# A change to a kernel

A Trainium2 kernel in Tile. Each change is traced through the code before it is run; then its result is given, and at the end why.

## The inputs

From the reference program:

~~~python
D_MODEL = 1024
BATCH = 1
SEQ = 256
DEPTH = 2
HEAD_DIM = 64
N_Q_HEADS = 8
N_KV_HEADS = 2
GQA_GROUP = N_Q_HEADS // N_KV_HEADS
ATTN_WIDTH = N_Q_HEADS * HEAD_DIM
KV_WIDTH = N_KV_HEADS * HEAD_DIM
QKV_COLS = ATTN_WIDTH + 2 * KV_WIDTH
CONV_WIDTH = D_MODEL - ATTN_WIDTH
IN_COLS = QKV_COLS + 3 * CONV_WIDTH
D_FF = 2752
BLOCK = 128
WINDOW = 128
N_BUCKETS = 32
MAX_DISTANCE = 128
GRID_W = 64
ROPE_THETA = 10000.0
SHORT_K = 3
HYENA_EMB = 33
HYENA_FILTER_WIDTH = 64
HYENA_MIN_DECAY = math.log(1e-2) / 0.3
HYENA_MAX_DECAY = math.log(1e-2) / 1.5
EPS = 1e-6
NEG_INF = -1e30
N_EVEN = (DEPTH + 1) // 2
N_ODD = DEPTH // 2
DA_HEADS = 4
DA_HEAD_DIM = 64
DA_WIDTH = DA_HEADS * 2 * DA_HEAD_DIM
CONV_CH = 512
CONV_WIDTH_2 = 31
SB_HEADS = 8
SB_HEAD_DIM = 64
SB_WIDTH = SB_HEADS * SB_HEAD_DIM
N_BRANCH = 3
Q_BLOCK = 128
MAX_POS_OFFSET = 1024
NEG_INF_2 = -1e30
IN_SIZES = (DA_WIDTH, DA_WIDTH, DA_WIDTH, 2 * CONV_CH, SB_WIDTH, SB_WIDTH, SB_WIDTH, N_BRANCH * D_MODEL)
def setup_inputs(seed=0):
    out = dict(first_inputs(seed))
    for name, value in second_inputs(seed + 1).items():
        if name != "x":
            out[name + "_2"] = value
    return out
def setup_inputs(seed=0):
    import zlib
    import numpy as np
    out = dict(_drawn_inputs(seed))
    spreads = {}
    factors = {'a_qk_g': 8.0,
     'a_sink': 8.0,
     'b_conv_b': 5.237,
     'c_qk_g': 8.0,
     'd_conv_b': 2.849,
     'd_f_b1': 3.05,
     'd_f_b2': 3.098,
     'd_f_b3': 3.26,
     'd_f_freq': 4.104,
     'norm_mix_g_2': 6.403,
     'qn_g_2': 8.0,
     'kn_g_2': 8.0,
     'lam_q1_2': 5.177,
     'lam_k1_2': 7.996,
     'lam_q2_2': 4.604,
     'lam_k2_2': 8.0,
     'subln_g_2': 6.625,
     'b_dw_2': 5.596,
     'conv_ln_g_2': 8.0,
     'conv_ln_b_2': 8.0,
     'b_proj_b_2': 6.734}
    for name, (base, spread) in spreads.items():
        noise = np.random.default_rng([zlib.crc32(name.encode()), seed]).standard_normal(out[name].shape)
        drawn = base * np.exp(spread * noise) if base else spread * noise
        out[name] = __import__('jax').numpy.asarray(drawn.astype(out[name].dtype))
    for name, factor in factors.items():
        out[name] = (out[name] * factor).astype(out[name].dtype)
    return out
~~~

## The kernel

This version passes the check below. Parts that the changes do not touch are left out, as marked.

~~~python
import itertools
import math
from contextlib import ExitStack, contextmanager
import numpy as np
import concourse.bass as bass
import concourse.tile as tile
from concourse import mybir
F32 = mybir.dt.float32
F32R = mybir.dt.float32r
BF = mybir.dt.bfloat16
I32 = mybir.dt.int32
AF = mybir.ActivationFunctionType
ALU = mybir.AluOpType
AX = mybir.AxisListType
PSUM = bass.MemoryType.PSUM
DRAM = bass.MemoryType.DRAM
P = 128
S = 256
D = 1024
EPS = 1e-6
NEG = -1e30
NRAW = 4
NHL = 3
OFF = 2000
OFFN = 5000
OFFT = 3000
# ... lines 27 to 32 stand in the diff
    c = {}
    c["c_ident"] = np.eye(P, dtype=f)
    i = np.arange(P)
    c["c_trig"] = np.stack([
        np.where(i[None, :] < i[:, None], f(0), f(NEG)),
        np.where(i[None, :] > i[:, None], f(NEG), f(0)),
        (i[:, None] < i[None, :]).astype(f),
    ], axis=1).astype(f)
    rel = np.arange(511) - 255
    n = np.abs(rel)
    edges = [8, 12, 16, 23, 32, 46, 64, 91]
    b = np.where(n < 8, n, 7 + sum((n >= e).astype(int) for e in edges))
    b = b + np.where(rel > 0, 16, 0)
    oh = np.zeros((32, 512), f)
    ok = n <= 128
    oh[b[ok], np.arange(511)[ok]] = 1.0
    c["c_t5"] = oh
    mk = np.zeros((1, 512), f)
    mk[0, :511][~ok] = NEG
    c["c_t5m"] = mk
    inv = 10000.0 ** (-np.arange(0, 32, 2, dtype=np.float64) / 32)
    t = np.arange(S)
    ang = np.concatenate([(t // 64)[:, None] * inv, (t % 64)[:, None] * inv], axis=1)
    c["c_ax"] = np.stack([np.cos(ang), np.sin(ang)], axis=1).astype(f)
    c["c_inv"] = (10000.0 ** (-np.arange(0, 64, 2, dtype=np.float64) / 64)).astype(f)[None]
    L = S
    tl = np.linspace(0.0, 1.0, L)[:, None]
    w = (2.0 * math.pi / L) * np.arange(L)[:, None]
    fr = np.linspace(1e-4, 15, 16)[None, :]
    c["c_hz"] = np.ascontiguousarray(
        np.concatenate([tl, np.cos(fr * w), -np.sin(fr * w)], axis=1).T).astype(f)
    deltas = np.abs(np.linspace(math.log(1e-2) / 0.3, math.log(1e-2) / 1.5, 512))
    dec = np.exp(-tl * deltas).astype(f)
    dec1 = dec.copy()
    dec1[0] = 0.0
    c["c_hd"] = np.stack([dec, dec1], axis=1)
# ... lines 69 to 74 left out
class Net:
    def __init__(self, tc, es, I, out):
        self.tc, self.nc, self.I, self.out = tc, tc.nc, I, out
        e = es.enter_context
        self.const = e(tc.tile_pool(name="const", bufs=1))
        self.wp = e(tc.tile_pool(name="wp", bufs=1))
        self.pp = e(tc.tile_pool(name="pp", bufs=1))
# ... lines 82 to 85 left out
        self.ph, self.bufs, self.late = None, {}, None
        self.yq, self.yn, self.ht, self.pc = {}, {}, {}, {}
        self.nrm, self.next = None, None
# ... lines 89 to 111 left out
    def t(self, tag, shape, dt=F32, name=None):
        name = name or tag
        if tag in self.side[1]:
            return self.side[0].tile(shape, dt, name=name, tag=tag, bufs=self.side[1][tag])
        if isinstance(self.bufs[tag], str):
            tag = self.bufs[tag]
        return self.ph.tile(shape, dt, name=name, tag=tag, bufs=self.bufs[tag])
    def raw(self, shape):
        return self.wp.tile(shape, F32, name="raw", tag="raw", bufs=NRAW)
    def whl(self, tag, shape, dt=F32R):
        return self.wp.tile(shape, dt, name=tag, tag=tag, bufs=NHL)
    def row4(self, tag, shape, dt=F32):
        return self.pp.tile(shape, dt, name=tag, tag=tag, bufs={"hh": 4, "y": 2, "gt": 1, "macc": 1}[tag])
    def sm(self, shape, dt=F32, name="sm"):
        return self.pp.tile(shape, dt, name=name, tag="sm", bufs=28)
    def vt(self, shape, name):
        return self.pp.tile(shape, F32, name=name, tag="v", bufs=2)
# ... lines 129 to 131 left out
        return self.pp.tile(shape, F32, name=name, tag="ns", bufs=8)
# ... lines 133 to 136 left out
    def fill(self):
        while self.fillers:
            try:
                next(self.fillers[0])
# ... lines 141 to 143 left out
    def pump(self):
# ... lines 145 to 147 left out
        if self.bg is not None:
            next(self.bg, None)
# ... lines 150 to 156 left out
    def wsplit(self, raw, shape, rows=P, tag=None):
# ... lines 158 to 161 left out
        with self.tc.high_priority(offset=OFF), ExitStack() as es:
# ... lines 163 to 165 left out
            self.split_into(raw, hi[:rows], lo[:rows], self.nc.gpsimd if self.fresh > 0 else None)
# ... lines 167 to 173 left out
    def rsqrt(self, v, tiles=None):
        nc = self.nc
        sh = list(v.shape)
        h, a, b = tiles or [self.sm(sh, name="rs") for _ in range(3)]
        hi = h.bitcast(I32)
        nc.vector.tensor_single_scalar(hi, v.bitcast(I32), 1, op=ALU.logical_shift_right)
# ... lines 180 to 197 left out
    def mod_unit(self, key, c):
        nc = self.nc
        cond, w, bias, kinds = self.mods[key]
        first = key == "a0" and c < 2
        cs = slice(c * D, c * D + D)
        wv = w.rearrange("(p k) n -> p k n", k=8)
        acc = self.row4("gt" if first and c == 0 else "macc", [P, D])
        def mac(raw, k):
            if k == 0:
                nc.vector.tensor_scalar(acc, raw, cond[:, 0:1], None, op0=ALU.mult)
            else:
                nc.vector.scalar_tensor_tensor(acc, raw, cond[:, k:k + 1], acc, op0=ALU.mult, op1=ALU.add)
        for k in range(8):
            late = "mraw" in self.bufs
            raw = self.t("mraw", [P, D]) if late else self.raw([P, D])
            nc.sync.dma_start(raw, wv[:, k, cs])
            self.flush()
            if late:
                self.late = lambda raw=raw, k=k: mac(raw, k)
            else:
                mac(raw, k)
# ... lines 219 to 223 left out
        if first:
# ... lines 225 to 261 left out
        nc, I = self.nc, self.I
# ... lines 263 to 280 left out
            for j in range(3):
                nc.sync.dma_start(cw[:, j, :].rearrange("p (q c) -> p q c", c=4),
                                  w[j:j + 1, :].rearrange("o (q p c) -> (o p) q c", p=P, c=4))
            cb = self.param(("cb", key), [P, nq * 4])
            nc.sync.dma_start(cb.rearrange("p (q c) -> p q c", c=4),
                              bias.rearrange("o (q p c) -> (o p) q c", p=P, c=4))
        yield
        for l in range(2):
            gb = self.param(("gb", l), [P, 2, 64])
            nc.sync.dma_start(gb[:, 0, :], I["qn_g_2"][l:l + 1].to_broadcast([P, 64]))
            nc.sync.dma_start(gb[:, 1, :], I["kn_g_2"][l:l + 1].to_broadcast([P, 64]))
            li = 0.8 - 0.6 * math.exp(-0.3 * l)
            gsub = self.param(("gsub", l), [P, 1], I["subln_g_2"][l:l + 1].rearrange("o p -> p o"))
            nc.vector.tensor_scalar(gsub, gsub, float(1.0 - li), None, op0=ALU.mult)
            cols = self.param(("cols", l), [P, 3, 4])
            for i, n in enumerate(("b_dw_2", "conv_ln_g_2", "conv_ln_b_2")):
                nc.sync.dma_start(cols[:, i, :], I[n][l:l + 1].rearrange("o (p c) -> (o p) c", c=4))
            self.param(("br", l), [P, 64], I["b_router_2"][l:l + 1].to_broadcast([P, 64]))
            v = self.t("s1", [P, 4, 64], name="lamv")
            for i, n in enumerate(("lam_q1_2", "lam_k1_2", "lam_q2_2", "lam_k2_2")):
                nc.sync.dma_start(v[:, i, :], I[n][l:l + 1].to_broadcast([P, 64]))
            s = self.sm([P, 2], name="lams")
            for i in range(2):
                nc.vector.tensor_tensor(v[:, 2 * i, :], v[:, 2 * i, :], v[:, 2 * i + 1, :], op=ALU.mult)
            nc.vector.tensor_reduce(s, v[:, 0::2, :], axis=AX.X, op=ALU.add)
            nc.scalar.activation(s, s, AF.Exp)
            o = self.param(("lam", l), [P, 1])
            nc.vector.scalar_tensor_tensor(o, s[:, 0:1], float(li), s[:, 1:2], op0=ALU.add, op1=ALU.subtract)
            yield
    def scale_shift(self, key, c):
        self.ensure(key, c + 1)
        sh, sc = self.mcol[key, c], self.mcol[key, c + 1]
        gs, gg = self.pp.tile([P, 8], F32, name="gs", tag="gs", bufs=2), self.pc["g", key, c]
        self.nc.vector.scalar_tensor_tensor(gs, sc, 1.0, gg, op0=ALU.add, op1=ALU.mult)
        return gs, sh
    def gate_row(self, src):
# ... lines 317 to 325 stand in the diff
        self.sq = nc.scalar.activation(y[:, cs], self.x[t][:, cs], AF.Square, accum_out=q[:, c:c + 1])
        if c == 0:
            nc.vector.tensor_scalar(q[:, 2:3], q[:, 0:1], 1.0 / D, EPS, op0=ALU.mult, op1=ALU.add)
    def norm_rows(self, t):
        nc = self.nc
        y, q = self.yq[t]
        with self.tc.high_priority(offset=OFFN + OFFT * t):
            v = q[:, 3:4]
            nc.vector.scalar_tensor_tensor(v, q[:, 1:2], 1.0 / D, q[:, 2:3], op0=ALU.mult, op1=ALU.add)
            s = self.ns([P, 2], "rn")
            h, a = s[:, 0:1], s[:, 1:2]
            nc.vector.tensor_single_scalar(h.bitcast(I32), v.bitcast(I32), 1, op=ALU.logical_shift_right)
            nc.vector.tensor_scalar(h.bitcast(I32), h.bitcast(I32), -1.0, float(0x5F3759DF), op0=ALU.mult, op1=ALU.add)
            for c in (3.0, 12.0, 768.0):
                nc.vector.scalar_tensor_tensor(a, h, v, h, op0=ALU.mult, op1=ALU.mult)
                nc.vector.scalar_tensor_tensor(h, a, c, h, op0=ALU.subtract, op1=ALU.mult)
            nc.vector.tensor_scalar(y[:, :P], self.ident, h, -1.0 / 8192, op0=ALU.mult, op1=ALU.mult)
        self.yn[t] = y, h
    def normed(self, t):
        if t not in self.yn:
            self.norm_rows(t)
        return self.yn[t]
    def modulated(self, t):
        if t in self.ht:
            return self.ht.pop(t)
        nc = self.nc
        y, _ = self.normed(t)
        (gs, sh), split = self.nrm
        v = self.vt([P, 8, P], "v")
        if split:
            a = self.row4("hh", [P, 8, P], F32R)
            b = self.row4("hh", [P, 8, P], F32R)
        with self.tc.high_priority(offset=OFFN):
            for g in range(2):
                pt = self.psum4("bg")
                for j in range(4):
                    nc.tensor.matmul(pt[:, j, :], self.x[t][:, g * 4 + j::8], y[:, :P], start=(j == 0), stop=(j == 3),
                                     skip_group_check=True)
                for j in range(4):
                    k = g * 4 + j
                    if j % 2:
                        nc.scalar.activation(v[:, k, :], pt[:, j, :], AF.Identity, scale=gs[:, k:k + 1], bias=sh[:, k:k + 1])
                    else:
                        nc.vector.tensor_scalar(v[:, k, :], pt[:, j, :], gs[:, k:k + 1], sh[:, k:k + 1],
# ... lines 370 to 374 left out
    def ahead_norm(self, t):
        if self.nrm is None:
            self.nrm = self.scale_shift(*self.next[0]), self.next[1]
        self.ht[t] = self.modulated(t)
# ... lines 379 to 387 left out
    def load4(self, wv, q, c0, N):
        raw = self.raw([P, 4, N])
        self.nc.sync.dma_start(raw, wv[:, q * 4:q * 4 + 4, c0:c0 + N])
        return raw
    def gemm(self, H, wv, K, c0, N, acc, first=True, last=True):
        nc = self.nc
        for q in range(K // 4):
            raw = self.ahead.pop(0) if self.ahead else self.load4(wv, q, c0, N)
            for h in range(2):
                w = self.wsplit(raw[:, 2 * h:2 * h + 2, :], [P, 2, N])
                for t in range(2):
                    for j in range(2):
                        k = q * 4 + h * 2 + j
                        self.mm3(acc[t][:, :N], H(k, t), (w[0][:, j, :], w[1][:, j, :]),
                                 first and k == 0, last and k == K - 1)
# ... lines 403 to 407 left out
    def resid(self, t, c, acc, gate, mul):
# ... lines 409 to 411 left out
        with self.tc.high_priority(offset=OFFN + OFFT * t):
            nc.vector.scalar_tensor_tensor(tmp, acc, mul, gate[:, cs], op0=ALU.mult, op1=ALU.mult)
            nc.vector.tensor_tensor(self.x[t][:, cs], self.x[t][:, cs], tmp, op=ALU.add)
            self.ssq_half(t, c)
    def last_gemm(self, units, gate, extra, mul=1.0):
# ... lines 417 to 420 left out
        for i, (mk, a) in enumerate(units):
# ... lines 422 to 425 left out
            if i < n - NHL - extra:
# ... lines 427 to 431 left out
        for t in range(2):
            for c in range(2):
                for i, w, a in tail:
                    self.mm3(acc[t][c], a(t), w(c), i == 0, i == n - 1)
                self.resid(t, c, acc[t][c], gate, mul)
            if t == 0:
                self.wait = self.sq
            self.ahead_norm(t)
    def k_units(self, w, H, sizes, tag, extra):
# ... lines 441 to 443 left out
        def mk(i):
            def f():
                q, j = divmod(i, 2)
                if j == 0:
                    raw = hold[q] = self.raw([P, 2, D])
                    w(raw, q)
# ... lines 450 to 476 left out
    def ffn(self, w1, w3, w2, norm, gate_fn, first):
        nc = self.nc
        bufs = dict(b4=3, s1=7, s2=4) if first else dict(mraw=6)
        with self.phase(G=24, sl=4, rt2=2, **bufs):
            H = self.begin(*norm)
            if first:
                self.more_mods()
                self.bg = self.setup()
            w1v = w1.rearrange("(p k) n -> p k n", k=8)
            w3v = w3.rearrange("(p k) n -> p k n", k=8)
            G = {}
            for n in range(6):
                if n < 5:
# ... lines 490 to 492 left out
                    N = 512
                else:
                    acc = [self.psum("mm") for _ in range(2)]
                    for q in range(2):
                        raw = self.raw([P, 4, 2, 192])
                        for m, wv in enumerate((w1v, w3v)):
                            nc.sync.dma_start(raw[:, :, m, :], wv[:, q * 4:q * 4 + 4, 2560:2752])
                        for h in range(2):
                            w = self.wsplit(raw[:, 2 * h:2 * h + 2], [P, 2, 2, 192])
# ... lines 502 to 507 left out
                    N = 192
# ... lines 509 to 511 left out
            if first:
                for _ in self.bg:
                    pass
                self.bg = None
            gate = gate_fn()
            def load(raw, q):
                if q < 10:
                    nc.sync.dma_start(raw, w2[q * 256:q * 256 + 256].rearrange("(k p) n -> p k n", p=P))
                else:
                    nc.sync.dma_start(raw[:, 0, :], w2[2560:2688])
                    nc.sync.dma_start(raw[:64, 1, :], w2[2688:2752])
            sizes = [P] * 21 + [64]
            XT = XTRA["ffn0" if first else "ffn"]
# ... lines 525 to 528 left out
            self.last_gemm(self.k_units(load, HG, sizes, *XT), gate, XT[1], 0.5)
# ... lines 530 to 552 left out
    def qkT(self, Q, K, gcol):
# ... lines 554 to 558 left out
        for t in range(2):
# ... lines 560 to 567 left out
            for g in range(2):
                gs = slice(g * 64, g * 64 + 64)
                if gcol is not None:
                    nc.vector.tensor_scalar(kz[g][gs, ts], pk[gs, :P], gcol[gs, 1:2], None, op0=ALU.mult)
                else:
                    nc.vector.tensor_copy(kz[g][gs, ts], pk[gs, :P])
# ... lines 574 to 624 left out
    def padded(self, src, pl, pr):
        nc = self.nc
        o = self.t("pad", [P, 4, pl + S + pr])
        nc.gpsimd.memset(o[:, :, 0:pl], 0.0)
        if pr:
            nc.gpsimd.memset(o[:, :, pl + S:pl + S + pr], 0.0)
# ... lines 631 to 653 left out
    def out_proj(self, w, parts, gate, xt):
        nc = self.nc
        wa = [w[0:512].rearrange("(k p) n -> p k n", p=P), w[512:1024].rearrange("(p k) n -> p k n", k=4)]
        def load(raw, q):
            i = 1 - q // 2
            nc.sync.dma_start(raw, wa[i][:, (q % 2) * 2:(q % 2) * 2 + 2, :])
# ... lines 660 to 662 left out
        self.last_gemm(self.k_units(load, H, [P] * 8, *xt), gate, xt[1])
    def t5_bias(self, table):
        nc, I = self.nc, self.I
# ... lines 666 to 692 left out
    def mixer_ab(self, w_in, w_out, norm, gate_fn):
        nc, I = self.nc, self.I
        with self.phase(G=6, b4=6, mraw=2, kz=2, e2=4, pad=1, B4=3, rt2=2):
            gcol, sink, cw, cb = (self.pc[k] for k in (("gcol",), ("sink",), ("cw", "ab"), ("cb", "ab")))
            H = self.begin(*norm)
# ... lines 698 to 728 left out
        nc, I = self.nc, self.I
# ... lines 730 to 807 left out
    def mixer_cd(self, w_in, w_out, norm, gate_fn):
        nc, I = self.nc, self.I
        with self.phase(G=4, b4=5, kz=2, e2=6, pad=2, B4=6, rt2="e2", w1=3, tab=1):
            ax = self.t("w1", [P, 2, 2, 32], name="ax")
# ... lines 812 to 820 left out
            H = self.begin(*norm)
# ... lines 822 to 824 left out
            for t in range(2):
                r = self.t("b4", [P, 640], name="rope")
                for i, (h0, nh) in enumerate(((0, 8), (8, 2))):
                    xv = T[t][:, h0 * 64:(h0 + nh) * 64].rearrange("p (h d e) -> p h d e", d=32, e=2)
                    rv = r[:, h0 * 64:(h0 + nh) * 64].rearrange("p (h e d) -> p h e d", d=32, e=2)
                    for e, op in ((0, ALU.subtract), (1, ALU.add)):
                        tmp = self.t("w1", [P, 8, 32], name="rtmp")
# ... lines 832 to 873 left out
            for c in range(4):
# ... lines 875 to 881 left out
                y = self.t("w1", [P, S], name="yc")
# ... lines 883 to 887 left out
    def setup2(self):
        nc, I = self.nc, self.I
# ... lines 890 to 898 left out
        pi = self.sm([P, 2], I32, name="posi")
# ... lines 900 to 912 left out
        nc.vector.tensor_single_scalar(a.bitcast(I32), r.bitcast(I32), 0x7FFFFFFF, op=ALU.bitwise_and)
# ... lines 914 to 921 left out
        nc, I = self.nc, self.I
# ... lines 923 to 972 left out
        nc, I = self.nc, self.I
# ... lines 974 to 1034 left out
        nc, I = self.nc, self.I
# ... lines 1036 to 1053 left out
    def dwconv(self, u, cw, cols):
        nc = self.nc
        o = self.t("B4", [P, 4, S], name="dw")
# ... lines 1057 to 1159 left out
    def mixer2(self, l, norm, gate_fn):
        nc, I = self.nc, self.I
        with self.phase(G=5, mraw=2, b4=6, b2=5, rt2="b2"):
            es = self.open_side(B4=2, pad=1, b3=1, e2=4, cw=1, tap=1)
            H = self.begin(*norm)
# ... lines 1165 to 1175 left out
            self.ring = self.open_side(ring=3)
# ... lines 1177 to 1184 left out
            mh = [self.row4("hh", [P, 8, P], F32R) for _ in range(4)]
            bb = self.row4("gt", [P, D])
            nc.sync.dma_start(bb, I["b_proj_b_2"][l:l + 1].to_broadcast([P, D]))
            pr = {0: (ya, I["w_proj_a_2"][l].rearrange("(k p) n -> p k n", p=P)),
                  1: (yb, I["w_proj_b_2"][l].rearrange("(p k) n -> p k n", k=4)),
                  2: (yc, I["w_proj_c_2"][l].rearrange("(k p) n -> p k n", p=P))}
            for n, i in enumerate((0, 2, 1)):
                G = gates(i)
                (h, lo), w = pr[i]
# ... lines 1194 to 1212 left out
            gate = gate_fn()
            w = I["w_out_2"][l].rearrange("(k p) n -> p k n", p=P)
            def load(raw, q):
                nc.sync.dma_start(raw, w[:, 2 * q:2 * q + 2, :])
            xt = XTRA["mix2"]
            self.last_gemm(self.k_units(load, lambda k, t: (mh[2 * t][:, k, :], mh[2 * t + 1][:, k, :]), [P] * 8, *xt), gate, xt[1])
    def route(self, hT, l):
        nc, I = self.nc, self.I
# ... lines 1221 to 1261 left out
        pp = self.psum("bg")
# ... lines 1263 to 1268 left out
        pos1, posm = r2("pos1"), r2("posm")
        nc.vector.scalar_tensor_tensor(pos1, pp[:, :P].rearrange("p (t e) -> p t e", t=2), 1.0, sel,
                                       op0=ALU.add, op1=ALU.mult)
        nc.vector.tensor_scalar(posm, pos1, -1.0, None, op0=ALU.add)
        cnt = self.t("r", [P, 65], name="cnt")
        nc.vector.tensor_copy(cnt[:, :64], pp[:, 128:192])
        nc.vector.tensor_copy(cnt[:64, 64:65], pp[:64, 192:193])
        return tuple([a[:, t, :] for t in range(2)] for a in (pos1, posm, wt)) + (cnt,)
    def overflow_list(self, pos1, w, cnt):
# ... lines 1278 to 1281 left out
        for dst, t_, src in ((ovb, tmp, cnt[:32, :64]), (ovc[:, 0:1], ovc[:, 1:2], cnt[:64, 64:65])):
# ... lines 1283 to 1291 left out
        oq = self.t("w1", [32, 2, 64], name="oq")
# ... lines 1293 to 1299 left out
        ohT = self.t("w1", [64, 2, 32], name="ohT")
        nc.vector.tensor_copy(ohT, pt[:64, 0:2, :32])
        pt = self.psum4("bg")
        for t in range(2):
            nc.tensor.transpose(pt[:64, t, :], pos1[t], self.ident)
            nc.tensor.transpose(pt[:64, 2 + t, :], w[t], self.ident)
        pw = self.t("yy", [64, 4, P], name="pw")
        nc.vector.tensor_copy(pw, pt[:64])
        ps = self.psum("bg")
        first = True
        for t in range(2):
            nc.tensor.matmul(ps[:, t * 32:t * 32 + 32], pw[:, t, :], ohT[:, 0, :], start=first, stop=False,
                             skip_group_check=True)
            first = False
# ... lines 1314 to 1319 left out
        pov = self.t("r", [P, 2, 36], name="pov")
        wov = self.t("r", [P, 2, 36], name="wov")
        nc.vector.memset(pov, -1.0)
        nc.vector.memset(wov, 0.0)
        nc.vector.tensor_scalar(pov[:, :, :32], ps[:, 0:64].rearrange("p (t j) -> p t j", t=2), -1.0, None, op0=ALU.add)
        nc.vector.tensor_copy(wov[:, :, :32], ps[:, 64:128].rearrange("p (t j) -> p t j", t=2))
        el = self.t("r", [1, 40], I32, name="el")
        nc.vector.memset(el, 0)
        nc.vector.tensor_copy(el[:, :33], ps[0:1, 128:161])
        return pov, wov, el
    def swiglu_rows(self, ps):
        nc = self.nc
        sl = self.t("w1", [P, S], name="sl2")
        g = self.t("w1", [P, S], name="g2")
        nc.scalar.activation(sl, ps[:, :S], AF.Silu)
        nc.vector.tensor_tensor(g, ps[:, S:], sl, op=ALU.mult)
        return g
    def pair_in(self, xd, c0, W):
        nc = self.nc
        ps = self.psum("bg")
        for m in range(2):
            for k in range(8):
                for e in range(2):
                    nc.tensor.matmul(ps[e * 64:e * 64 + 64, m * S:m * S + S], xd(k, c0 + e * 64), W[e][m](k),
                                     start=(m == 0 and k == 0), stop=(k == 7), skip_group_check=True)
        return ps
    def pair_out(self, ps, W, Dw, cw, gate):
        nc = self.nc
        g = self.swiglu_rows(ps)
        pt = self.psum4("tr")
        for k in range(2):
            nc.tensor.transpose(pt[:, k, :], g[:, k::2], self.ident)
        for t in range(2):
            nc.tensor.transpose(pt[:, 2 + t, :], Dw[t][:, cw:cw + P], self.ident)
        gT = self.t("w1", [P, 2, P], name="gT")
        nc.scalar.activation(gT, pt[:, 0:2, :], AF.Copy)
        Sm = self.t("w1", [P, 2, P], F32R, name="Sm")
        ws = self.sm([P, 1], name="ws")
        nc.vector.tensor_scalar(Sm, pt[:, 2:4, :], 0.0, None, op0=ALU.is_gt)
        nc.vector.tensor_reduce(ws, pt[:, 2:4, :], axis=AX.XY, op=ALU.add)
        yh = self.t("yy", [P, D], F32R, name="yh")
        yl = self.t("yy", [P, D], F32R, name="yl")
        for c in range(2):
            cs = slice(c * 512, c * 512 + 512)
            py = self.psum("mm")
            for k in range(2):
                for e in range(2):
                    nc.tensor.matmul(py[e * 64:e * 64 + 64, :], gT[:, k, e * 64:e * 64 + 64], W[e][2](k)[:, cs],
                                     start=(k == 0), stop=(k == 1))
# ... lines 1369 to 1375 stand in the diff
            for c in range(2):
                cs = slice(c * 512, c * 512 + 512)
                ps = self.psum("mm")
                for i, (Sm, yh, yl) in enumerate(pairs):
                    nc.tensor.matmul(ps, Sm[:, t, :], yh[:, cs], start=(i == 0), stop=False)
                    nc.tensor.matmul(ps, Sm[:, t, :], yl[:, cs], start=False, stop=(i == n - 1))
# ... lines 1382 to 1390 stand in the diff
        nc.vector.tensor_tensor(self.x[t][:, cs], self.x[t][:, cs], ps, op=ALU.add)
    def load_w8(self, src, slot):
        nc = self.nc
        if slot in ("hl", "yy", "y", "v"):
            sh = [P, 4 * S]
            a = [self.whl(x, sh, F32) if slot == "hl" else self.t("yy", sh, name="ws") if slot == "yy" else
                 self.row4("y", sh) if slot == "y" else self.vt(sh, "vs") for x in ("whi", "wlo")]
            for i in range(2):
                nc.sync.dma_start(a[i], src[:, i, :])
            return a
        w = self.raw([P, 2, 4 * S]) if slot == "raw" else self.t("ring", [P, 2, 4 * S])
        nc.sync.dma_start(w, src)
        return [w[:, 0, :], w[:, 1, :]]
    def load_pair(self, l, experts, slots):
        out = [[], []]
        for n in ("w1_2", "w3_2", "w2_2"):
            w = self.I[n][l]
            for o, e in zip(out, experts):
                s = w[e:e + 1] if isinstance(e, int) else w[bass.ds(e, 1)]
                if n == "w2_2":
                    a = self.load_w8(s.rearrange("o (p k) n -> p (o k) n", k=2), next(slots))
                    o.append(lambda k, a=a: a[k])
                else:
                    a = self.load_w8(s.rearrange("o (p h k) n -> p (o h) (k n)", h=2, k=4), next(slots))
                    o.append(lambda k, a=a: a[k // 4][:, (k % 4) * S:(k % 4) * S + S])
        return out
    def shared_in(self, l, hT, SL):
        nc, I = self.nc, self.I
        sw, gT = [], self.pp.tile([P, 2, 2, P], F32, name="gTs", tag="wr", bufs=1)
        for n in ("ws1_2", "ws3_2"):
            sw.append(self.load_w8(I[n][l].rearrange("(p h k) n -> p h (k n)", h=2, k=4), next(SL)))
        acc = [self.psum("mm") for _ in range(2)]
        for t in range(2):
            for m in range(2):
                for k in range(8):
                    nc.tensor.matmul(acc[t][:, m * S:m * S + S], hT[t][:, k, :],
                                     sw[m][k // 4][:, (k % 4) * S:(k % 4) * S + S],
                                     start=(m == 0 and k == 0), stop=(k == 7), skip_group_check=True)
        for t in range(2):
            g = self.swiglu_rows(acc[t])
            pt = self.psum4("tr")
            for k in range(2):
# ... lines 1433 to 1440 stand in the diff
                py = self.psum("mm")
                for k in range(2):
                    self.nc.tensor.matmul(py, gT[:, t, k, :], w[k][:, cs], start=(k == 0), stop=(k == 1))
                self.add_gated(t, cs, py, gate)
    def overflow_dispatch(self, xo, Dw, pov, wov, hh, hl, gs, sh):
        nc = self.nc
        Dh = self.t("w1", [P, 2, 2, 64], F32R, name="Dho")
        for t in range(2):
            nc.vector.tensor_tensor(Dh[:, t], self.iota[:, None, :].to_broadcast([P, 2, 64]),
                                    pov[:, t, 0:2, None].to_broadcast([P, 2, 64]), op=ALU.is_equal)
            nc.vector.tensor_tensor(Dw[:, t], Dh[:, t].bitcast(F32),
                                    wov[:, t, 0:2, None].to_broadcast([P, 2, 64]), op=ALU.mult)
        for kk in range(2):
            ps = self.psum4("mm")
            for j in range(4):
                k = kk * 4 + j
                for t in range(2):
                    dv = Dh[:, t].rearrange("p e s -> p (e s)")
                    for i, h in enumerate((hh, hl)):
                        nc.tensor.matmul(ps[:, j, :], h[t][:, k, :], dv, start=(j == 0 and t == 0 and i == 0),
                                         stop=(t == 1 and i == 1), skip_group_check=True)
            for j in range(4):
                k = kk * 4 + j
                nc.scalar.activation(xo[:, k, :], ps[:, j, :], AF.Identity, scale=gs[:, k:k + 1], bias=sh[:, k:k + 1])
    def dispatch(self, h, posm, w, hh, hl, gs, sh):
        nc = self.nc
        Dh, Dw = [], []
        es = slice(h * 4, h * 4 + 4)
        for t in range(2):
            d = self.t("D2", [P, 4, 64], F32R, name="Dh")
            nc.vector.tensor_tensor(d, self.iota[:, None, :].to_broadcast([P, 4, 64]),
                                    posm[t][:, es, None].to_broadcast([P, 4, 64]), op=ALU.is_equal)
            dw = self.t("D2", [P, S], name="Dw")
            nc.vector.tensor_tensor(dw.rearrange("p (e s) -> p e s", e=4), d.bitcast(F32),
                                    w[t][:, es, None].to_broadcast([P, 4, 64]), op=ALU.mult)
            Dh.append(d)
            Dw.append(dw)
        xd = self.t("xd", [P, 8, S])
        for kk in range(4):
            ps = self.psum("mm")
            for j in range(2):
                k = kk * 2 + j
                for t in range(2):
                    for n, a in enumerate((hh, hl)):
                        nc.tensor.matmul(ps[:, j * S:j * S + S], a[t][:, k, :], Dh[t], start=(j + t + n == 0),
                                         stop=(t + n == 2), skip_group_check=True)
            for j in range(2):
                k = kk * 2 + j
                if j == 0:
                    nc.scalar.activation(xd[:, k, :], ps[:, :S], AF.Identity, scale=gs[:, k:k + 1], bias=sh[:, k:k + 1])
                else:
                    nc.vector.tensor_scalar(xd[:, k, :], ps[:, S:], gs[:, k:k + 1], sh[:, k:k + 1],
                                            op0=ALU.mult, op1=ALU.add)
        return xd, Dw
    def moe(self, l, gate_fn):
        nc, I = self.nc, self.I
        with self.ring, self.phase(r=7, r2=8, D2=8, w1=8, yy=6, xd=2):
            hT = self.begin(f"b{l}", 3, False)
            gs, sh = self.mds
            hh, hl = [], []
            for t in range(2):
                y, r = self.yn.pop(t)
                a = self.row4("hh", [P, 8, P], F32R)
                b = self.row4("hh", [P, 8, P], F32R)
                nc.gpsimd.tensor_scalar(y, self.x[t], r, -1.0 / 8192, op0=ALU.mult, op1=ALU.mult)
                v = y.rearrange("t (p k) -> t k p", k=8)
                nc.scalar.activation(a, v, AF.Copy)
                nc.gpsimd.tensor_tensor(b, v, a.bitcast(F32), op=ALU.subtract)
                hh.append(a)
# ... lines 1510 to 1517 stand in the diff
            nw = self.load_pair(l, [0, 1], SL)
            pairs = []
            for h in range(16):
                xd, Dw = nxt
                for pr in range(2):
                    W, e = nw, h * 4 + pr * 2 + 2
# ... lines 1524 to 1566 stand in the diff
            for c in range(2):
                self.ssq_half(t, c)
    def store_x(self, dst):
        for t in range(2):
            self.nc.sync.dma_start(dst[t * P:t * P + P], self.x[t])
    def bias8(self, key, b, n):
        return self.param(("bm", key), [P, n, 8], b.rearrange("o (c p k) -> (o p) c k", p=P, k=8))
    def start_mods(self):
        I = self.I
        self.cond = [self.cond_cols(I["c"], "cond1")]
        self.mods["a0"] = (self.cond[0], I["w_mod"][0], self.bias8("a0", I["b_mod"][0:1], 9), "ccr" * 3)
        self.norm_param("a0", 0, I["norm_g"][0, 0:1])
        self.fillers.append(self.mod("a0"))
    def more_mods(self):
        I = self.I
        cond = self.cond_cols(I["c_2"], "cond2")
        self.mods["a1"] = (self.cond[0], I["w_mod"][1], self.bias8("a1", I["b_mod"][1:2], 9), "ccr" * 3)
        for l in range(2):
            self.mods[f"b{l}"] = (cond, I["w_mod_2"][l], self.bias8(f"b{l}", I["b_mod_2"][l:l + 1], 6),
                                  ["c", "c", "r"] * 2)
        self.fillers += [self.mod(k) for k in ("a1", "b0", "b1")]
    def gate(self, key, c):
        self.ensure(key, c)
        return self.gate_row(self.md[key][:, c * D:c * D + D])
    def sub1(self, l, i):
        I = self.I
        key = f"a{l}"
        norm = key, 3 * i
        self.next = [((f"a{l}", 3 * i + 3), True), ((f"a{l + 1}", 0), True), (("b0", 0), True)][0 if i < 2 else 1 + l]
        def gate():
            return self.gate(key, 3 * i + 2)
        if i == 1:
            self.pace = PACE["mix"]
            (self.mixer_ab, self.mixer_cd)[l](I["w_in"][l], I["w_out"][l], norm, gate)
        else:
            self.pace = PACE["ffn"]
            j = i // 2
            self.ffn(I["ffn_w1"][l, j], I["ffn_w3"][l, j], I["ffn_w2"][l, j], norm, gate, l == 0 and i == 0)
    def sub2m(self, l):
        self.pace = PACE["mix2"]
        key = f"b{l}"
        self.next = (key, 3), False
        self.mixer2(l, (key, 0), lambda: self.gate(key, 2))
# ... lines 1610 to 1615 stand in the diff
        yield from self.t5_bias(self.I["rel_table"])
        yield from self.hyena()
        yield from self.setup2()
    def run(self):
        I = self.I
        self.load_x(I["x"][0])
        self.start_mods()
        for l in range(2):
            for i in range(3):
                self.sub1(l, i)
        for l in range(2):
            self.sub2m(l)
            self.sub2f(l)
        self.store_x(self.out[0])
NAMES = """x c rel_table norm_g w_mod b_mod w_in w_out ffn_w1 ffn_w3 ffn_w2 a_qk_g a_sink b_conv_w b_conv_b c_qk_g
d_conv_w d_conv_b d_f_w1 d_f_b1 d_f_w2 d_f_b2 d_f_w3 d_f_b3 d_f_w4 d_f_freq d_skip c_2 positions_2 w_mod_2 b_mod_2
norm_mix_g_2 norm_ffn_g_2 w_in_2 qn_g_2 kn_g_2 lam_q1_2 lam_k1_2 lam_q2_2 lam_k2_2 subln_g_2 w_proj_a_2 w_dw_2 b_dw_2
conv_ln_g_2 conv_ln_b_2 w_proj_b_2 b_proj_b_2 w_proj_c_2 w_out_2 w_router_2 b_router_2 w1_2 w3_2 w2_2 ws1_2 ws3_2
ws2_2""".split()
def kernel(**inputs):
    import concourse.bacc as bacc
    from concourse.bass_utils import run_bass_kernel_spmd
    nc = bacc.Bacc("TRN2", target_bir_lowering=False, num_devices=1)
    arrays, aps = {}, {}
    for name in NAMES:
        arrays["in_" + name] = np.ascontiguousarray(inputs[name])
    for name, a in constants().items():
        arrays["in_" + name] = a
    for name, a in arrays.items():
        aps[name[3:]] = nc.dram_tensor(name, a.shape, mybir.dt.from_np(a.dtype), kind="ExternalInput").ap()
    out = nc.dram_tensor("out_0", (1, S, D), F32, kind="ExternalOutput").ap()
    with tile.TileContext(nc) as tc:
        with ExitStack() as es:
            Net(tc, es, aps, out).run()
    r = run_bass_kernel_spmd(nc, [arrays], core_ids=[0])
    return r.results[0]["out_0"]
~~~

## The check

Each version is built for the chip and then run in the instruction-level simulator with its race detector on. The run must end, and the outputs must be finite and agree with the reference within bounds. A version can fail by a data race, a semaphore race, a deadlock, NaN or inf, wrong values, a read of memory that it has not written, or a refusal by the build. The simulator fills memory that was never written with NaN and refuses most reads of bytes that still belong to an earlier tile. Tile gives a tile its slot at its first write; tiles of one tag take their slots in the order in which the code first writes them, while other ready work may be reordered; a deadlock over slots is found when the kernel is built.

## Change 1, to the kernel above

~~~diff
--- before.py
+++ after.py
@@ -27,6 +27,7 @@
 QUIET = (2, 1)
 FRESH = 3
 XTRA = {"ffn0": ("b4", 0), "ffn": ("mraw", 0), "ab": ("G", 3), "cd": ("G", 2), "mix2": ("G", 2)}
+LOOP = 12
 PACE = {"ffn": 1.4, "mix": 0.5, "mix2": 1.0}
 def constants():
     f = np.float32
@@ -317,9 +318,9 @@
         t = self.row4("gt", [P, D])
         self.nc.sync.dma_start(t, src.to_broadcast([P, D]))
         return t
-    def ssq_half(self, t, c, again=False):
-        nc = self.nc
-        if c == 0 and not again:
+    def ssq_half(self, t, c):
+        nc = self.nc
+        if c == 0:
             self.yq[t] = (self.row4("y", [P, D]), self.ns([P, 4], "ssq"))
         y, q = self.yq[t]
         cs = slice(c * 512, c * 512 + 512)
@@ -1369,7 +1370,7 @@
             nc.vector.scalar_tensor_tensor(py, py, ws, gate[:, cs], op0=ALU.mult, op1=ALU.mult)
             self.split_into(py, yh[:, cs], yl[:, cs])
         return Sm, yh, yl
-    def combine(self, pairs, norm=None):
+    def combine(self, pairs, norm=False):
         nc = self.nc
         n = len(pairs)
         for t in range(2):
@@ -1382,9 +1383,9 @@
                 with self.tc.high_priority(offset=OFFN if norm else 0):
                     nc.vector.tensor_tensor(self.x[t][:, cs], self.x[t][:, cs], ps, op=ALU.add)
                     if norm:
-                        self.ssq_half(t, c, norm == "again")
+                        self.ssq_half(t, c)
             if norm:
-                self.norm_rows(t)
+                self.ahead_norm(t)
     def add_gated(self, t, cs, ps, gate):
         nc = self.nc
         nc.vector.tensor_tensor(ps, ps, gate[:, cs], op=ALU.mult)
@@ -1433,8 +1434,8 @@
                 nc.tensor.transpose(pt[:, k, :], g[:, k::2], self.ident)
             nc.scalar.activation(gT[:, t], pt[:, 0:2, :], AF.Copy)
         return gT
-    def shared_out(self, l, gT, gate, SL):
-        w = self.load_w8(self.I["ws2_2"][l].rearrange("(p k) n -> p k n", k=2), next(SL))
+    def shared_out(self, l, gT, gate):
+        w = self.load_w8(self.I["ws2_2"][l].rearrange("(p k) n -> p k n", k=2), "yy")
         for t in range(2):
             for c in range(2):
                 cs = slice(c * 512, c * 512 + 512)
@@ -1510,8 +1511,9 @@
                 hl.append(b)
             with self.tc.high_priority(offset=OFFN):
                 pos1, posm, w, cnt = self.route(hT, l)
-            slots = ["ring"] * 3 + ["raw"] * NRAW + ["hl"] * NHL
-            SL = itertools.chain(slots, ["yy"] * 2, itertools.cycle(["y", "v"] + slots))
+            rest = ["hl"] * NHL + ["y", "v"]
+            slots = ["ring"] * 2 + ["raw"] * NRAW + ["ring"] + rest
+            SL = itertools.chain(["ring"] * 3 + ["raw"] * NRAW + ["hl"] * NHL + ["yy", "yy", "y", "v"], itertools.cycle(slots))
             gate = gate_fn()
             gT = self.shared_in(l, hT, SL)
             nxt = self.dispatch(0, posm, w, hh, hl, gs, sh)
@@ -1524,43 +1526,43 @@
                     if e < 64:
                         nw = self.load_pair(l, [e, e + 1], SL)
                     ps = self.pair_in(lambda k, c: xd[:, k, c:c + 64], pr * P, W)
-                    if pr == 0 and h:
+                    if pr == 0 and pairs:
                         self.combine(pairs)
                         pairs = []
                     if pr == 0 and h == 2:
-                        self.shared_out(l, gT, gate, SL)
-                    if pr == 0:
-                        pass
-                    elif h < 15:
+                        self.shared_out(l, gT, gate)
+                    if pr and h < 15:
                         nxt = self.dispatch(h + 1, posm, w, hh, hl, gs, sh)
-                    else:
-                        xo = self.t("xd", [P, 8, P], name="xo")
-                        Do = self.t("D2", [P, 2, 2, 64], name="Do")
-                        self.overflow_dispatch(xo, Do, pov, wov, hh, hl, gs, sh)
                     pairs.append(self.pair_out(ps, W, Dw, pr * P, gate))
                 if h == 3:
-                    pov, wov, el = self.overflow_list(pos1, w, cnt)
-            self.combine(pairs, l == 0 and "first")
+                    over = self.overflow_list(pos1, w, cnt)
+                if h == LOOP:
+                    self.combine(pairs)
+                    pairs = []
+                    self.overflow(l, over, hh, hl, gs, sh, gate, ["yy"] + rest)
             if l == 0:
                 wv = I["w_in_2"][1].rearrange("(p k) n -> p k n", k=8)
                 self.ahead = [self.load4(wv, q, c * 512, 512) for c in range(2) for q in range(2)]
-            slots = itertools.chain(["ring"] * 3, ["hl"] * 3)
-            n = nc.values_load(el[0:1, 32:33], min_val=0, max_val=31)
-            with self.tc.For_i(0, n, 2):
-                W = self.load_pair(l, [nc.sync.value_load(el[0:1, i:i + 1], min_val=0, max_val=63) for i in range(2)], slots)
-                def advance():
-                    for a in (pov, wov):
-                        s = self.t("w1", [P, 2, 36], name="shf")
-                        nc.vector.tensor_copy(s, a)
-                        nc.vector.tensor_copy(a[:, :, :34], s[:, :, 2:])
-                    s = self.t("w1", [1, 40], I32, name="els")
-                    nc.vector.tensor_copy(s, el)
-                    nc.vector.tensor_copy(el[:, :30], s[:, 2:32])
-                    self.overflow_dispatch(xo, Do, pov, wov, hh, hl, gs, sh)
-                dw = [Do[:, t].rearrange("p e s -> p (e s)") for t in range(2)]
-                pair = self.pair_out(self.pair_in(lambda k, c: xo[:, k, c:c + 64], 0, W), W, dw, 0, gate)
-                self.combine([pair], l == 0 and "again")
-                advance()
+            self.combine(pairs, l == 0)
+    def overflow(self, l, over, hh, hl, gs, sh, gate, slots):
+        nc = self.nc
+        pov, wov, el = over
+        n = nc.values_load(el[0:1, 32:33], min_val=0, max_val=31)
+        with self.tc.For_i(0, n, 2):
+            W = self.load_pair(l, [nc.sync.value_load(el[0:1, i:i + 1], min_val=0, max_val=63) for i in range(2)],
+                               iter(slots))
+            xo = self.t("yy", [P, 8, P], name="xo")
+            Do = self.t("D2", [P, 2, 2, 64], name="Do")
+            self.overflow_dispatch(xo, Do, pov, wov, hh, hl, gs, sh)
+            dw = [Do[:, t].rearrange("p e s -> p (e s)") for t in range(2)]
+            self.combine([self.pair_out(self.pair_in(lambda k, c: xo[:, k, c:c + 64], 0, W), W, dw, 0, gate)])
+            for a in (pov, wov):
+                s = self.t("w1", [P, 2, 36], name="shf")
+                nc.vector.tensor_copy(s, a)
+                nc.vector.tensor_copy(a[:, :, :34], s[:, :, 2:])
+            s = self.t("w1", [1, 40], I32, name="els")
+            nc.vector.tensor_copy(s, el)
+            nc.vector.tensor_copy(el[:, :30], s[:, 2:32])
     def load_x(self, src):
         for t in range(2):
             self.nc.sync.dma_start(self.x[t], src[t * P:t * P + P])
@@ -1610,6 +1612,7 @@
     def sub2f(self, l):
         key = f"b{l}"
         self.ensure(key, 5)
+        self.next = ("b1", 0), True
         self.moe(l, lambda: self.gate(key, 5))
     def setup(self):
         yield from self.params()
~~~

### Trace

1. The diff, hunk by hunk.
- `LOOP = 12`: a new constant, the value of `h` at which the overflow loop runs.
- `ssq_half`: `again` goes; `c == 0` always takes a "y" tile (2 slots) and an "ns" tile.
- `combine`: `norm` becomes a flag, and `ahead_norm(t)` replaces `norm_rows(t)`; tags "y", "v", "hh", PSUM "bg".
- `shared_out`: the weights go to tag "yy" (6 slots) and no longer draw from `SL`.
- `moe` slots: a new prefix and cycle for `SL`; tags "ring" (3), "raw" (4), "whi" and "wlo" (3 each), "yy", "y", "v".
- `moe` loop: the dynamic loop moves into `overflow`, called at `h == 12` with `["yy"] + rest`; `xo` moves from "xd" to "yy"; `Do` stays in "D2"; both are made in the body; the last `combine` follows the `self.ahead` loads.
- `sub2f`: sets `self.next = ("b1", 0), True`.

2. The sequence `SL`. The prefix has 3 + 4 + 3 + 4 = 14 entries, indices 0 to 13. The cycle has 12: ring, ring, raw ×4, ring, hl ×3, y, v. `shared_in` takes indices 0 and 1, so expert pair p takes 2+6p to 7+6p, in the order w1 e0, w1 e1, w3 e0, w3 e1, w2 e0, w2 e1.
- Pair 0: ring, raw ×4, hl.
- Pair 1: hl, hl, yy, yy, y, v.
- Even p ≥ 2 (cycle position 6(p−2) mod 12 = 0): ring, ring, raw ×4.
- Odd p ≥ 3: ring, hl, hl, hl, y, v.
- Pair 31, the last: odd, loaded at h = 15, pr = 0 (e = 62).

3. Does the static steady state fit? The loads of pair p+1 are written before `pair_in` and `pair_out` of pair p. An even and an odd pair together hold ring 3 of 3, raw 4 of 4, hl 3 of 3, y 2 of 2 and v 2 of 2. Pair p+2 waits only on readers of pair p, which precede its loads in the code. At the start, ring holds ws1, ws3 and pair 0's w1; pair 2 takes the first two, whose readers stand in `shared_in`. The counts match the buffer numbers exactly.

4. Does "yy" hold six at most in the static part? At h = 0, pr = 0, pair 1's w3 takes four tiles and `pair_out` of pair 0 adds `yh`, `yl`: six. At pr = 1 `pair_in` of pair 1 frees the four before `pair_out` needs two. At h = 2, pr = 0, `combine(pairs)` stands before `shared_out`, whose two tiles join two from `pair_out`: four. At h = 3, `pw` joins four pair tiles: five. No allocation waits on a later reader.

5. What is live when `overflow` is entered at h = 12? At pr = 1, e = 48 + 2 + 2 = 52, so pair 26 has been loaded for use at h = 13. It is even: ring 2 and raw 4 stay held across the loop. The loop's slots are yy, hl, hl, hl, y, v; ring and raw are not among them. Pair 25 (ring, hl ×3, y, v) has had all its readers written by `pair_out` at pr = 1, and `self.combine(pairs)` consumes the four "yy" tiles. Every slot the body names can be free at entry; the parity of `LOOP` closes the suspicion of a wait on pair 26.

6. Counts inside the body.
- "yy": two `ws` tiles, `xo`, `yh`, `yl`: 5 of 6. `xo` is 8 × 128 × 4 = 4096 bytes per partition, the size of `yh`, so the tag does not grow.
- "D2": `dispatch(13)` holds `Dh` ×2 and `Dw` ×2, and `Do` makes at most 5 of 8.
- "w1": `Dho`, `sl2`, `g2`, `gT`, `Sm`, `shf` ×2, `els`: 8 of 8.
- "hh": all four are live and only read; `combine([...])` has `norm` False and allocates none.
- "xd": no use in the body; the tile of `dispatch(13)` waits for h = 13.
`iter(slots)` gives six entries for the six `next(slots)` calls of `load_pair`.

7. Who writes the new tiles before they are read? `overflow_dispatch` writes `Dw[:, t]` for both t and `xo[:, k, :]` for k = 0 to 7 before `pair_in` and `pair_out` read them. `pov`, `wov`, `el` are written at h = 3 under tag "r", and `over` exists by h = 12. Trip 0 dispatches columns 0:2 of `pov` with experts `el[0]`, `el[1]`, then shifts by two; trip 1 sees the original columns 2:4; the last trip shifts with no consumer. The old order (dispatch before the loop, shift and dispatch at its end) yields the same pairs. With n = 0 nothing runs. The shifts write `pov`, `wov` after their reads on VectorE and `el` after `value_load`, in the same order of read then write that Tile tracks per tile.

8. Are the values unchanged by the move? The overflow contribution reads `hh`, `hl`, `gs`, `sh`, `gate`, `pov`, `wov`, none of which depends on the running `self.x`. It is added by `tensor_tensor(self.x[t][:, cs], ..., op=ALU.add)`, so only the order of fp32 additions moves. After the loop `pairs = []`, and `if pr == 0 and pairs` skips the empty `combine` at h = 13; at h = 0 it skips likewise. Pairs 30 and 31 go through the final `combine`, which now sees the complete `x`, so one pass of `ssq_half` suffices.

9. The final `combine` for l = 0. `ssq_half(t, 0)` takes "y"; pair 31's w2 e0 holds both slots until `pair_out`, earlier in the code. `modulated` takes `v` from "v" (pair 31's w2 e1, read by the same `pair_out`) and, with split True, two "hh" tiles per t; the last readers of `hh`, `hl` are `dispatch(15)` at h = 14. `self.yn` was emptied by `self.yn.pop(t)`, so `normed` runs `norm_rows` afresh. `scale_shift("b1", 0)` takes the second "gs" slot, beside the live `gs`. Its `ensure("b1", 1)` may run `mod_unit`, which would ask for "raw" while `self.ahead` holds all four. `ensure`, `begin` (which must reset `self.nrm`) and the pacing are left out. `sub2f` calls `ensure(key, 5)` on "b0" only, and the fillers run in the order a1, b0, b1, so the printed lines show neither that b1 is pending nor that it is done.

10. The `self.ahead` loads. Four `load4` tiles take "raw" from pair 30, whose readers end at h = 15, pr = 0, before them in the code. For l = 1 `norm` is False and `self.next` goes unused. No new operand kind appears: DMAs into F32 SBUF tiles on `nc.sync`, and "yy" weights read by matmul as `shared_out` reads `w[k][:, cs]`.

11. Weighing. No printed line produces a race, an unwritten read or a wrong value, and the slot counts close exactly at ring 3, raw 4, hl 3, y 2, v 2. The riskiest new access is the loop's load into "hl", "y" and "v" between pairs 25 and 27, closed by `LOOP = 12`, which leaves only the even pair 26 live in ring and raw. The remaining risk is a slot deadlock: `ensure("b1", 1)` against the four `self.ahead` tiles, or the allocator's handling of static work on both sides of the dynamic loop, both in lines left out. The forecast is a pass, with deadlock the likeliest alternative.

Verdict before the run: it passes the check (chance of passing: 62 in 100).

### Result

The version passed the check.

## Why change 1 passed

A near version deadlocked:

~~~text
DeadlockException: Deadlock detected!
Tile gt_17084 (needed by I-17085, InstDMACopy from kernel.py::1188) is waiting for a slot of tag 'gt' (without tag= or offset=, a tile's tag is its name) of pool 'pp' (bufs=1); all of that tag's slots are held by gt_11415.
Tile whi_14826 (needed by I-14790, BassTileLoopBlock from kernel.py::1551) is waiting for a slot of tag 'whi' (without tag= or offset=, a tile's tag is its name) of pool 'wp' (bufs=3); only 2 of that tag's slots are held (by whi_14617, whi_14621), but this control-flow block can't start until as many are free as its body uses.
[cut]
~~~

From that version to this one:

~~~diff
--- before.py
+++ after.py
@@ -1512,7 +1512,7 @@
             with self.tc.high_priority(offset=OFFN):
                 pos1, posm, w, cnt = self.route(hT, l)
-            one, two = ["ring"] * 3 + ["hl"] * NHL, ["raw"] * NRAW + ["y", "v"]
-            SL = itertools.chain(["ring"] * 3 + ["raw"] * NRAW + ["hl"] * NHL, ["yy"] * 2, ["y", "v", "ring", "ring"],
-                                 itertools.cycle(two + one))
+            rest = ["hl"] * NHL + ["y", "v"]
+            slots = ["ring"] * 2 + ["raw"] * NRAW + ["ring"] + rest
+            SL = itertools.chain(["ring"] * 3 + ["raw"] * NRAW + ["hl"] * NHL + ["yy", "yy", "y", "v"], itertools.cycle(slots))
             gate = gate_fn()
             gT = self.shared_in(l, hT, SL)
@@ -1540,5 +1540,5 @@
                     self.combine(pairs)
                     pairs = []
-                    self.overflow(l, over, hh, hl, gs, sh, gate, one)
+                    self.overflow(l, over, hh, hl, gs, sh, gate, ["yy"] + rest)
             if l == 0:
                 wv = I["w_in_2"][1].rearrange("(p k) n -> p k n", k=8)
~~~

The change could most easily have broken on slots. `overflow` now runs a dynamic loop at `h == LOOP`, while the next expert pair is already loaded. The near version's message states the rule: a control-flow block "can't start until as many are free as its body uses".

With `LOOP = 12`, pair 26 (e = 52) is loaded before the loop and read only at h = 13. Here the cycle `slots` gives it ring ×2 and raw ×4. The body draws on `["yy"] + rest`, that is yy, hl ×3, y, v, which shares no tag with pair 26.

In the near version the prefix has 10 + 2 + 4 = 16 entries and the cycle `two + one` has 12. Pair 26 takes indices 158 to 163, cycle positions (158 − 16) mod 12 = 10 onward: hl, hl, raw ×4. The body gets `one`, with three "hl" entries, so it needs all 3 "whi" slots. Two are held, by `whi_14617` and `whi_14621` in the message, matching the two "hl" entries of pair 26, whose readers stand after the loop. The wait of `gt_17084` likely follows from it, since `gate` cannot be released. That deadlock is found at the build and gives no program. This version on a chip: not run.

The trace in hindsight. Step 5 decided it: pair 26 holds ring and raw, the body names neither. Steps 2 and 3 recount correctly.

Step 5's "the four "yy" tiles" holds: at h = 12, pr = 0 `combine` emptied `pairs` before pair 24's `pair_out`, then pair 25 was added, giving two pairs with `yh`, `yl` each, which is four; the count stands. Step 5's "the parity of `LOOP`" is false: pair 2h + 2 is even for every h; the layout of the cycle closes it. Step 11's "closed by `LOOP = 12`" repeats that error: the near version has the same `LOOP` and deadlocked.

Step 9 rested on the left-out `ensure` and `begin`. The pass settles that doubt, and the doubt of step 11 on static work around the loop, for this build.

To carry over. When a dynamic loop moves into the middle of a prefetching pipeline, list by tag the tiles written before the loop and read after it, and check that for every tag on that list the held count plus the body's count stays within `bufs`.
